# A change to a kernel

A Trainium2 kernel in raw Bass. Each change is traced through the code before it is run; then its result is given, and at the end why.

## The inputs

From the reference program:

~~~python
D_MODEL = 1024
BATCH = 1
SEQ = 512
DEPTH = 1
D_CONV = D_MODEL
CONV_A_WIDTH = 3
EXPAND = 2
D_INNER = EXPAND * D_MODEL
HEAD_DIM = 64
N_HEADS = D_INNER // HEAD_DIM
N_GROUPS = 4
D_STATE = 128
SSD_CONV_WIDTH = 4
CHUNK = 128
D_XBC = D_INNER + 2 * N_GROUPS * D_STATE
D_FF = 2816
FFN_CONV_WIDTH = 3
N_IN = 2 * D_MODEL + 3 * D_CONV + D_INNER + D_XBC + N_HEADS
EPS = 1e-5
DT_MIN = 1e-3
DT_MAX = 1e-1
HGRN_KDIM = 128
HGRN_VDIM = 128
HGRN_HEADS = D_MODEL // HGRN_KDIM
HGRN_WIDTH = HGRN_HEADS * HGRN_KDIM
GLA_CHUNK = 64
SG_CHUNK = 128
SG_GROUP_CH = 128
SG_GROUPS = D_MODEL // SG_GROUP_CH
SG_WIDTH = SG_GROUPS * SG_GROUP_CH
IN_SPLITS = (HGRN_WIDTH, HGRN_WIDTH, HGRN_WIDTH, HGRN_WIDTH, HGRN_WIDTH,
             SG_WIDTH, SG_WIDTH, SG_WIDTH, D_MODEL, D_MODEL)
IN_WIDTH = 5 * HGRN_WIDTH + 3 * SG_WIDTH + 2 * D_MODEL
RMS_EPS = 1e-6
LN_EPS = 1e-5
LB_FLOOR = 1e-20
_drawn_inputs = setup_inputs
def setup_inputs(seed=0):
    out = dict(first_inputs(seed))
    for name, value in second_inputs(seed + 1).items():
        if name != "x":
            out[name + "_2"] = value
    return out
def setup_inputs(seed=0):
    import zlib
    import numpy as np
    out = dict(_drawn_inputs(seed))
    spreads = {}
    factors = {'ssd_conv_b': 3.712,
     'd_skip': 7.921,
     'ssd_norm_w': 5.303,
     'norm_ffn_w': 3.828,
     'ffn_conv_b': 5.904,
     'gnorm_w_2': 4.373,
     'ln_w_2': 6.084,
     'ln_b_2': 30.778,
     'b_s_2': 2.825}
    for name, (base, spread) in spreads.items():
        noise = np.random.default_rng([zlib.crc32(name.encode()), seed]).standard_normal(out[name].shape)
        drawn = base * np.exp(spread * noise) if base else spread * noise
        out[name] = __import__('jax').numpy.asarray(drawn.astype(out[name].dtype))
    for name, factor in factors.items():
        out[name] = (out[name] * factor).astype(out[name].dtype)
    return out
~~~

## The kernel

This version passes the check below. Parts that the changes do not touch are left out, as marked.

~~~python
from contextlib import ExitStack
import numpy as np
import concourse.bass as bass
from concourse import mybir
P = 128
T = 512
D = 1024
KT = D // P
D_INNER = 2 * D
HEADS = 32
HEAD_DIM = 64
GROUPS = 4
D_STATE = 128
D_XBC = D_INNER + 2 * GROUPS * D_STATE
D_FF = 2816
FT = D_FF // P
NCH = T // P
# ... lines 18 to 27 left out
LOG_SET = "natural_log_exp_and_others"
# ... lines 29 to 33 left out
GATE_A, GATE_S, B_A, C_A, V_A, Z, XBC = np.cumsum([0, D, D, D, D, D, D_INNER]).tolist()
DT = XBC + D_XBC
Q2, FF2, FB2, I2, GA2, U2, V2, GB2, MA2, MB2 = (D * k for k in range(10))
PARAMS = [
    ("norm_mix_w", KT), ("conv_a_w", 3 * KT), ("ssd_conv_w", 4 * D_XBC // P), ("ssd_conv_b", D_XBC // P),
    ("dt_bias", 1), ("a_log", 1), ("d_skip", D_INNER // P), ("ssd_norm_w", D_INNER // P),
    ("norm_ffn_w", KT), ("ffn_conv_w", 3 * FT), ("ffn_conv_b", FT), ("final_norm_w", KT),
    ("norm_w_2", KT), ("lower_bounds_2", 2 * KT), ("gnorm_w_2", 1), ("ln_w_2", KT), ("ln_b_2", KT),
    ("final_norm_w_2", KT),
# ... lines 43 to 48 stand in the diff
        keys += [("conv_c", j), ("conv_v", j), ("conv_b", j)]
# ... lines 50 to 61 stand in the diff
    keys += [("down", j, part) for j in range(KT) for part in range(3)]
    return keys
PROLOGUE = ([("v", j) for j in range(KT)] + [("f", 0), ("b", 0), ("q", 0), ("i", 0), ("u", 0), ("u", 1)])
FILL = [
# ... lines 66 to 75 left out
VISIT = [
# ... lines 77 to 101 left out
NLEV = len(LEVEL_STEP)
# ... lines 103 to 128 left out
def stream():
    keys = first_stream() + PROLOGUE
    for h in range(KT):
        keys += head_blocks(h)
    keys += [("pa", j) for j in range(KT)] + [("out", j) for j in range(KT)]
    return keys
STREAM = stream()
AT = {k: n for n, k in enumerate(STREAM)}
# ... lines 137 to 147 stand in the diff
    ctx = ExitStack()
    with ctx:
        base = [-(-nc.sbuf_base // 64) * 64]
        def place(name, shape, dtype, at):
            return nc.alloc_sbuf_tensor_at(name, shape, dtype, offset=at)
        def fixed(name, shape, dtype):
            size = int(np.prod(shape[1:])) * (1 if dtype == U8 else 4)
            at = base[0]
            base[0] += -(-size // 64) * 64
            return place(name, shape, dtype, at)
        def sem(name):
            return ctx.enter_context(nc.semaphore(name))
# ... lines 160 to 169 left out
        cst = fixed("cst", [P, 5, P], F32)
        ident, ones, upper = cst[:, 0], cst[:, 1], cst[:, 2]
        identR = fixed("identR", [P, P], F32R)
        masks = fixed("masks", [P, len(LEVELS), T], U8)
        tok_at = base[0]
        tok = fixed("tok", [P, 3, NCH, HEADS], F32)
        decay_b = fixed("decay_b", [P, NCH, HEADS], F32)
        acum_at = base[0]
# ... lines 178 to 184 stand in the diff
        sums = fixed("sums", [P, T], F32)
        F = base[0]
        K = 1024
        def pcol(name, k=0):
            return par[:, PCOL[name] + k:PCOL[name] + k + 1]
        M = place("M", [P, KT, T], F32, F)
# ... lines 191 to 193 left out
        Y = place("Y", [P, 2 * KT, T], F32, F + 16 * K)
        m_high = place("m_high", [P, KT, T], F32R, F + 16 * K)
        m_low = place("m_low", [P, KT, T], F32R, F + 32 * K)
        t0 = F + 48 * K
        stage = place("stage", [P, 2, 3, T], F32, t0)
        conv_p = place("conv_p", [P, T], F32, t0 + 12 * K)
# ... lines 200 to 219 stand in the diff
        h1_raw = place("h1_raw", [P, T], F32, F + 88 * K)
        h1_conv = place("h1_conv", [P, T], F32, F + 90 * K)
        h3_raw = place("h3_raw", [P, T], F32, F + 92 * K)
        sq = place("sq", [P, 2, T], F32, F + 96 * K)
        sq_b = place("sq_b", [P, 2, T], F32, F + 100 * K)
        scaled = place("scaled", [P, 2, T], F32, F + 104 * K)
# ... lines 226 to 230 left out
        def here(name, shape, dtype=F32):
            at = zone[0]
# ... lines 233 to 270 left out
        side = ps[ACCS:]
        landed = [sem(f"landed{s}") for s in range(RAW_RING)]
        hi_done, lo_done, block_done = sem("hi_done"), sem("lo_done"), sem("block_done")
        acc_free = [sem(f"acc_free{s}") for s in range(ACCS)]
        s_par, s_cst, s_masks, s_out = sem("s_par"), sem("s_cst"), sem("s_masks"), sem("s_out")
        s_x = [sem(f"s_x{k}") for k in range(KT // 2)]
        vstep, astep = sem("vstep"), sem("astep")
        s_init, s_fin = sem("s_init"), sem("s_fin")
        n_sq, n_odd, n_sum, n_stat, n_root, n_prod = (sem(f"norm_{k}") for k in "sq odd sum stat root prod".split())
        n_scaled, n_high, s_split = sem("norm_scaled"), sem("norm_high"), sem("s_split")
# ... lines 281 to 291 stand in the diff
        lb_a, lb_v = sem("lb_a"), sem("lb_v")
        v_sum, v_cent, v_sq, v_added, v_rstd = (sem(f"ln_{k}") for k in "sum cent sq added rstd".split())
        visit = sem("visit")
        mx_scaled, mx_biased, mx_split = sem("mix_scaled"), sem("mix_biased"), sem("mix_split")
        t_done, t_free, f4_done, f4_free = sem("turn_done"), sem("turn_free"), sem("fourth_done"), sem("fourth_free")
        g_soft, g_log, g_low = sem("gate_soft"), sem("gate_log"), sem("gate_low")
        x_diff, x_exp, x_pair, x_mm, x_put = (sem(f"hg_{k}") for k in "diff exp pair mm put".split())
        e_key, e_tot, e_exp, e_mul = (sem(f"edge_{k}") for k in "key tot exp mul".split())
        o_mm, o_sq, o_rstd, o_taken, ya_split, n_split = (
            sem(k) for k in "o_mm o_sq o_rstd o_taken ya_split n_split".split())
# ... lines 302 to 313 left out
        def bank(key):
            return ps[TILE[key] % ACCS]
        def wait_block(eng, key):
            eng.wait_ge(block_done, AT[key] + 1)
        def wait_taken(eng, key):
            eng.wait_ge(acc_free[TILE[key] % ACCS], TILE[key] // ACCS + 1)
        def give(ins, key):
            ins.then_inc(acc_free[TILE[key] % ACCS], 1)
        def wait_for(eng, s, count):
            if count > 0:
                eng.wait_ge(s, count)
# ... lines 325 to 338 left out
        def _(pe):
            def wblock(key, moving, k0=0, k1=KT, first=0, at=0, start=True, stop=True, ready=None):
                xh, xl = moving
                n = AT[key]
                acc = bank(key)
                if k0 == first:
                    if start:
                        wait_for(pe, acc_free[TILE[key] % ACCS], TILE[key] // ACCS)
                    pe.wait_ge(lo_done, n + 1)
                for k in range(k0, k1):
                    if ready:
                        pe.wait_ge(ready[0], ready[1] + k + 1)
                    for j, (w, x) in enumerate(((w_high[:, n % HI_RING], xh), (w_high[:, n % HI_RING], xl),
                                                (w_low[:, n % RAW_RING], xh))):
                        ins = pe.matmul(acc[:], w[:, k], x[:, at + k],
                                        start=start and k == first and j == 0,
# ... lines 355 to 361 stand in the diff
                xh, xl = moving
                for k in range(KT):
                    pe.wait_ge(ready, base + k + 1)
                    for key in (first, second):
# ... lines 366 to 374 stand in the diff
                        pe.wait_ge(n_sum, summed)
                    pe.matmul(side[part][:], ones, total[:], start=True, stop=False)
                for part, (total, last) in enumerate(((sums, sq), (sums_b, sq_b))[:2 if both else 1]):
                    if part == 0:
                        pe.wait_ge(n_sq, squared)
                    pe.matmul(side[part][:], ones, last[:, (KT - 1) % 2], start=False, stop=True).then_inc(n_stat, 1)
            def turn(use, src, chunks):
                wait_for(pe, t_free, TURN[use])
# ... lines 383 to 388 left out
            U = (u_high, u_low)
# ... lines 390 to 408 left out
            for j in range(3):
                for c in range(NCH):
                    k = j * NCH + c
                    pe.transpose(side[0][:, k * HEADS:(k + 1) * HEADS], dtw[:, j, c * P:(c + 1) * P],
                                 cst[0:HEADS, 0, 0:HEADS])
            pe.matmul(side[1][:, 0:NCH * HEADS], cst[0:HEADS, 1], dsmall[:, 1],
                      start=True, stop=True).then_inc(d_turned, 1)
# ... lines 416 to 489 stand in the diff
            for j in range(FT):
                if j == 0:
                    pair_blocks(("up1", j), ("up3", j), U, s_split, KT)
                else:
                    wblock(("up1", j), U)
                    wblock(("up3", j), U)
            for j in range(KT):
                for part in range(3):
                    k0 = 0 if part < 2 else 3 * KT - FT
                    at = part * KT if part < 2 else FT - KT
                    wblock(("down", j, part), (f_high, f_low), k0=k0, first=k0, at=at, start=part == 0, stop=part == 2,
                           ready=None if j else (f_split, at))
# ... lines 502 to 508 left out
            def level(h, n):
                at = NLEV * h + n
                pe.wait_ge(x_pair, at + 1)
                wait_for(pe, x_put, at - 1)
                for c in range(NCH):
                    cs = slice(c * P, (c + 1) * P)
                    ins = pe.matmul(side[at % 2][:, cs], XL[:, at % 3, 0, cs], XL[:, at % 3, 1, cs], start=True, stop=True)
                ins.then_inc(x_mm, 1)
            def state(h, d):
# ... lines 518 to 534 left out
            def output(h):
# ... lines 536 to 539 left out
                for c in range(NCH):
                    cs = slice(c * P, (c + 1) * P)
# ... lines 542 to 584 left out
            for h in range(KT):
                blocks = head_blocks(h)
                steps = half_steps(h)
                for c, key in enumerate(blocks):
                    moving = (b_high, b_low) if key[0] == "pb" else U
# ... lines 590 to 602 left out
        def _(act):
# ... lines 604 to 610 left out
            def ahead(key):
                high(AT[key] + AHEAD)
            def evac(key, out, func=ACT.Copy, rows=P, **kw):
                wait_block(act, key)
                give(act.activation(out, bank(key)[0:rows], func, **kw), key)
# ... lines 616 to 653 left out
            act.activation(dtw[:, 4], dtw[:, 4], ACT.Ln, bias=1.0).then_inc(d_ln, 1)
            act.activation(dsmall[:, 0, 0:1], par[0:HEADS, PCOL["a_log"]:PCOL["a_log"] + 1], ACT.Exp).then_inc(d_ln, 1)
            act.wait_ge(d_acum, 1)
            act.activation(dtw[:, 2], dtw[:, 2], ACT.Exp).then_inc(d_exp, 1)
            act.activation(dsmall[:, 0, 4:8], dtw[:, 1, P - 1::P], ACT.Exp).then_inc(d_exp, 1)
            for j in range(KT):
                ahead(("gate_a", j))
# ... lines 661 to 700 stand in the diff
                    act.preload_act_table_set(LOG_SET)
                else:
                    square(0, j - 1, X[:, j - 1])
# ... lines 704 to 936 left out
        def _(dve):
# ... lines 938 to 945 left out
            def ahead(key):
                low(AT[key] + AHEAD)
            def split(value, high, lowp, done):
                link(cp(high, value))
                tt(lowp, value, high.bitcast(F32), ALU.subtract).then_inc(done, 1)
            def causal(out, x, taps, bias=None):
                if bias is None:
                    link(ts(out, x, taps[-1], None, ALU.mult))
                else:
                    link(ts(out, x, taps[-1], bias, ALU.mult, ALU.add))
                for s in range(1, len(taps)):
                    ins = stt(out[:, s:], x[:, :T - s], taps[-1 - s], out[:, s:], ALU.mult, ALU.add)
                    if s < len(taps) - 1:
                        link(ins)
                return ins
# ... lines 961 to 992 left out
            for j in range(KT):
                st = stage[:, j % 2]
# ... lines 995 to 1027 left out
            cp(decay_b[:].rearrange("p c h -> p (c h)"), side[1][:, 0:NCH * HEADS]).then_inc(d_tok, 1)
            for j in range(KT):
                key = ("a_out", j)
                ahead(key)
                wait_block(dve, key)
# ... lines 1033 to 1154 stand in the diff
                wait_taken(dve, key)
                dve.sem_inc(x_added, 1)
                if j < 2:
                    return
# ... lines 1159 to 1169 left out
            for j in range(FT):
                ahead(("up1", j))
                wait_taken(dve, ("up1", j))
                taps = [pcol("ffn_conv_w", k * FT + j) for k in range(3)]
# ... lines 1174 to 1292 left out
                def add_square(k):
                    dve.wait_ge(v_sq, k + 1)
                    if k == 1:
                        tt(mixed[:], ln_sq[0], ln_sq[1], ALU.add).then_inc(v_added, 2)
                    elif k:
                        dve.wait_ge(v_added, k)
                        tt(mixed[:], mixed[:], ln_sq[k % 2], ALU.add).then_inc(v_added, 1)
# ... lines 1300 to 1331 left out
            def states(h, d):
                dve.wait_ge(f4_done, FOURTH[("state", h, d)] + 1)
                dve.wait_ge(e_tot, h + 1)
                order = (0, 1, 2) if d == 0 else (2, 1, 0)
                for k, n in enumerate(order):
                    st = side[4][:, n * P:(n + 1) * P]
                    if k == 0:
                        ins = cp(Sd[:, d, n], st)
                    else:
                        c = n if d == 0 else n + 1
                        ins = stt(Sd[:, d, n], Sd[:, d, order[k - 1]], dtot[:, d, c:c + 1], st, ALU.mult, ALU.add)
                    if k < 2:
                        link(ins)
                ins.then_inc(f4_free, 1)
# ... lines 1346 to 1467 left out
    def cut(m, at, k0=0):
        return m[k0 * P:(k0 + KT) * P, at:at + P].reshape(KT, P, P).transpose(1, 0, 2)
    first = dict(conv_c=C_A, conv_v=V_A, conv_b=B_A, gate_a=GATE_A, gate_s=GATE_S, ssd_b=XBC + D_INNER,
                 ssd_c=XBC + D_INNER + GROUPS * D_STATE, ssd_x=XBC, ssd_z=Z)
    second = dict(q=Q2, f=FF2, b=FB2, i=I2, ga=GA2, u=U2, v=V2, gb=GB2, ma=MA2, mb=MB2)
# ... lines 1473 to 1524 left out
~~~

## The check

Each version is built for the chip and then run in the instruction-level simulator with its race detector on. The run must end, and the outputs must be finite and agree with the reference within bounds. A version can fail by a data race, a semaphore race, a deadlock, NaN or inf, wrong values, a read of memory that it has not written, or a refusal by the build. The simulator fills memory that was never written with NaN and refuses most reads of bytes that still belong to an earlier tile.

## Change 1, to the kernel above

~~~diff
--- before.py
+++ after.py
@@ -43,6 +43,23 @@
 ]
 PCOL = dict(zip([n for n, _ in PARAMS], np.cumsum([0] + [c for _, c in PARAMS]).tolist()))
 NPAR = sum(c for _, c in PARAMS)
+SSD_ZONE = []
+for _g in range(GROUPS):
+    SSD_ZONE += [("ssd_b", _g), ("ssd_c", _g)]
+    SSD_ZONE += [("ssd_x", 4 * _g + _j) for _j in range(4)] + [("ssd_z", 4 * _g + _j) for _j in range(4)]
+SSD_ZONE += [("gate_s", _j) for _j in range(KT)]
+TEN = 10
+TAKE = {12: 0, 14: 1, 17: 2, 18: 3}
+S_OUT = [("s_out", 0, 0), ("s_out", 1, 0), ("s_out", 0, 1), ("s_out", 1, 1)]
+S_OUT += [("s_out", _j, _half) for _j in range(2, KT) for _half in range(2)]
+def third_uses():
+    out = []
+    for g in range(GROUPS):
+        if g >= 2:
+            out += [("stat", g - 2)]
+        out += [("b", g), ("cb", g)] + [("x", g, j) for j in range(4)] + [("state", g)]
+    return {k: n for n, k in enumerate(out + [("stat", 2), ("stat", 3)])}
+THIRD = third_uses()
 def first_stream():
     keys = []
     for j in range(KT):
@@ -50,12 +67,7 @@
     keys += [("dt", 0)]
     keys += [("gate_a", j) for j in range(KT)]
     keys += [("a_out", j) for j in range(KT)]
-    for g in range(GROUPS):
-        keys += [("ssd_b", g), ("ssd_c", g)]
-        keys += [("ssd_x", 4 * g + j) for j in range(4)]
-        keys += [("ssd_z", 4 * g + j) for j in range(4)]
-    keys += [("gate_s", j) for j in range(KT)]
-    keys += [("s_out", j, half) for j in range(KT) for half in range(2)]
+    keys += SSD_ZONE + S_OUT
     keys += [("o", j) for j in range(KT)]
     for j in range(FT):
         keys += [("up1", j), ("up3", j)]
@@ -137,11 +149,9 @@
 NBLK = len(STREAM)
 assert len(AT) == NBLK
 def tiles():
-    out, t = {}, -1
+    order, out = {}, {}
     for k in STREAM:
-        if len(k) == 2 or k[2] == 0:
-            t += 1
-        out[k] = t
+        out[k] = order.setdefault(k[:2], len(order))
     return out
 TILE = tiles()
 def build(nc, x_in, wall, par_in, consts_in, masks_in, ws_in, bs_in, spill, out):
@@ -178,7 +188,6 @@
         acum_high = fixed("acum_high", [HEADS, T], F32R)
         acum_low = fixed("acum_low", [HEADS, T], F32R)
         ws_t = place("ws_t", [P, KT, P], F32, acum_at)
-        pick = fixed("pick", [HEADS, 2, HEADS // GROUPS], F32R)
         lbc = fixed("lbc", [P, 6, 2 * KT], F32)
         eps = fixed("eps", [P, 4], F32)
         w_both = fixed("w_both", [P, KT], F32)
@@ -200,20 +209,18 @@
         conv_o = place("conv_o", [P, T], F32, t0 + 14 * K)
         dtw = place("dtw", [HEADS, 8, T], F32, t0 + 22 * K)
         dsmall = place("dsmall", [HEADS, 2, NCH * HEADS], F32, t0 + 38 * K)
-        raw_x = place("raw_x", [P, 2, T], F32, t0)
-        Bc = place("Bc", [P, T], F32, t0 + 4 * K)
-        Cc = place("Cc", [P, T], F32, t0 + 6 * K)
-        Btok = place("Btok", [P, NCH, P], F32, t0 + 8 * K)
-        CBm = place("CBm", [P, NCH, P], F32, t0 + 10 * K)
-        xs = place("xs", [P, 2, T], F32, t0 + 12 * K)
-        xdt = place("xdt", [P, NCH, T], F32, t0 + 16 * K)
-        xdec = place("xdec", [P, NCH - 1, T], F32, t0 + 24 * K)
-        seg = place("seg", [P, 2, T], F32, t0 + 30 * K)
-        cexp = place("cexp", [P, 2, T], F32, t0 + 34 * K)
-        gsum = place("gsum", [P, GROUPS, T], F32, t0 + 38 * K)
-        sig_s = place("sig_s", [P, KT, T], F32, t0)
-        groot = place("groot", [P, GROUPS, T], F32, t0 + 16 * K)
-        y_high = place("y_high", [P, 2 * KT, T], F32R, t0 + 16 * K)
+        y_high = place("y_high", [P, 2 * KT, T], F32R, t0)
+        Bc = place("Bc", [P, T], F32, t0)
+        Cc = place("Cc", [P, 2, T], F32, t0 + 2 * K)
+        CBm = place("CBm", [P, 2, NCH, P], F32, t0 + 6 * K)
+        xdt = place("xdt", [P, NCH, T], F32, t0 + 10 * K)
+        xdec = place("xdec", [P, NCH - 1, T], F32, t0 + 18 * K)
+        seg = place("seg", [P, 2, T], F32, t0 + 24 * K)
+        cexp = place("cexp", [P, 2, T], F32, t0 + 28 * K)
+        zs = place("zs", [P, 4, T], F32, t0 + 32 * K)
+        gsum = place("gsum", [P, GROUPS, T], F32, t0 + 40 * K)
+        Btok = place("Btok", [P, NCH, P], F32, t0 + 48 * K)
+        sig_s = place("sig_s", [P, KT, T], F32, t0 + 48 * K)
         y_low = place("y_low", [P, 2 * KT, T], F32R, act_at)
         f_high = place("f_high", [P, FT, T], F32R, F)
         f_low = place("f_low", [P, FT, T], F32R, F + 44 * K)
@@ -281,11 +288,12 @@
         a_used, a_split = sem("a_used"), sem("a_split")
         d_ln, d_acum, d_exp, d_done, d_turned, d_tok = (
             sem(f"dt_{k}") for k in "ln acum exp done turned tok".split())
-        c_ready, c_used, c_silu = sem("conv_ready"), sem("conv_used"), sem("conv_silu")
-        s_turned, s_cb, s_taken = sem("ssd_turned"), sem("ssd_cb"), sem("ssd_taken")
-        s_scaled, s_pick = sem("ssd_scaled"), sem("ssd_pick")
+        c_tap, c_silu = sem("conv_tap"), sem("conv_silu")
+        s3_done, s3_free, st_done, st_taken, s_scaled = (
+            sem(f"ssd_{k}") for k in "third third_free state state_taken scaled".split())
         s_seg, s_min, s_exp, s_mat, s_y, s_ytaken = (sem(f"ssd_{k}") for k in "seg min exp mat y ytaken".split())
-        g_sq, g_stat, g_root, y_split, m_split = (sem(k) for k in "g_sq g_stat g_root y_split m_split".split())
+        z_done, y_gated, g_sq, g_sum, g_root = (sem(k) for k in "z_done y_gated g_sq g_sum g_root".split())
+        y_normed, y_cast, y_split, m_split = (sem(k) for k in "y_normed y_cast y_split m_split".split())
         f_conv, f_silu, f_used, f_split = (sem(f"mlp_{k}") for k in "conv silu used split".split())
         x_added, x_scaled = sem("x_added"), sem("x_scaled")
         s_ws, s_spill, s_back = sem("s_ws"), sem("s_spill"), sem("s_back")
@@ -355,7 +363,7 @@
                                         stop=stop and k == KT - 1 and j == 2)
                 if k1 == KT:
                     ins.then_inc(block_done, 1)
-            def pair_blocks(first, second, moving, ready, base):
+            def pair_blocks(first, second, moving, ready, base, stop=True, between=None):
                 for key in (first, second):
                     wait_for(pe, acc_free[TILE[key] % ACCS], TILE[key] // ACCS)
                     pe.wait_ge(lo_done, AT[key] + 1)
@@ -366,9 +374,12 @@
                         n = AT[key]
                         for j, (w, x) in enumerate(((w_high[:, n % HI_RING], xh), (w_high[:, n % HI_RING], xl),
                                                     (w_low[:, n % RAW_RING], xh))):
-                            ins = pe.matmul(bank(key)[:], w[:, k], x[:, k], start=k == 0 and j == 0, stop=k == KT - 1 and j == 2)
+                            ins = pe.matmul(bank(key)[:], w[:, k], x[:, k], start=k == 0 and j == 0,
+                                            stop=stop and k == KT - 1 and j == 2)
                         if k == KT - 1:
                             ins.then_inc(block_done, 1)
+                    if between and k == KT // 2:
+                        between()
             def stat(summed, squared, both=False):
                 for part, (total, last) in enumerate(((sums, sq), (sums_b, sq_b))[:2 if both else 1]):
                     if part == 0:
@@ -416,74 +427,84 @@
             pe.wait_ge(a_split, KT)
             for j in range(KT):
                 wblock(("a_out", j), (a_high, a_low))
-            def ssd_group(g):
-                turned = [8 * g]
-                def turn_ssd(src, silu):
-                    pe.wait_ge(c_silu, 6 * g + silu + 1)
-                    wait_for(pe, s_taken, turned[0])
-                    for c in range(NCH):
-                        ins = pe.transpose(side[3][:, c * P:(c + 1) * P], src[:, c * P:(c + 1) * P], ident)
-                    ins.then_inc(s_turned, 1)
-                    turned[0] += 1
-                def seg_rows(h):
-                    wait_for(pe, s_exp, 16 * g + 2 * h - 2)
-                    for n, part in enumerate((acum_high, acum_low)):
-                        ins = pe.matmul(side[h % 2][:], pick[:, g % 2, h:h + 1].to_broadcast([HEADS, P]), part[:],
-                                        start=n == 0, stop=n == 1)
-                    ins.then_inc(s_seg, 1)
-                def head_y(h):
-                    rows = slice(HEAD_DIM * (h % 2), HEAD_DIM * (h % 2) + HEAD_DIM)
-                    hs = slice(h * HEAD_DIM, (h + 1) * HEAD_DIM)
-                    if h % 2 == 0:
-                        wait_for(pe, s_ytaken, 4 * g + h // 2)
-                    pe.wait_ge(s_mat, 16 * g + 2 * h + 2)
-                    for c in range(NCH):
-                        cs = slice(c * P, (c + 1) * P)
-                        ins = pe.matmul(side[2][rows, cs], xdt[:, c, hs], seg[:, h % 2, cs], start=True, stop=c == 0)
-                        if c:
-                            ins = pe.matmul(side[2][rows, cs], xdec[:, c - 1, hs], cexp[:, h % 2, cs],
-                                            start=False, stop=True)
-                    ins.then_inc(s_y, 1)
-                wblock(("ssd_b", g), U)
-                wblock(("ssd_c", g), U)
-                wblock(("ssd_x", 4 * g), U)
-                turn_ssd(Bc, 0)
+            def third(use):
+                wait_for(pe, s3_free, THIRD[use])
+                return side[3]
+            def turn_ssd(use, src, silu):
+                pe.wait_ge(c_silu, silu + 1)
+                bank3 = third(use)
+                for c in range(NCH):
+                    ins = pe.transpose(bank3[:, c * P:(c + 1) * P], src[:, c * P:(c + 1) * P], ident)
+                ins.then_inc(s3_done, 1)
+            def products(g):
                 pe.wait_ge(c_silu, 6 * g + 2)
-                wait_for(pe, s_ytaken, 4 * g)
+                bank3 = third(("cb", g))
                 for c in range(NCH):
                     cs = slice(c * P, (c + 1) * P)
-                    ins = pe.matmul(side[2][:, cs], Bc[:, cs], Cc[:, cs], start=True, stop=True)
-                ins.then_inc(s_cb, 1)
-                for j in range(4):
-                    wblock(("ssd_x", 4 * g + j + 1) if j < 3 else ("ssd_z", 4 * g), U)
-                    turn_ssd(xs[:, j % 2], 2 + j)
-                pe.wait_ge(s_pick, g + 1)
-                seg_rows(0)
-                seg_rows(1)
+                    ins = pe.matmul(bank3[:, cs], Bc[:, cs], Cc[:, g % 2, cs], start=True, stop=True)
+                ins.then_inc(s3_done, 1)
+            def new_states(g):
+                pe.wait_ge(s_scaled, 4 * g + 4)
+                pe.wait_ge(s3_free, THIRD[("b", g)] + 1)
                 for c in range(NCH - 1):
-                    pe.wait_ge(s_scaled, 4 * g + 4)
-                    wait_for(pe, s_taken, turned[0])
-                    pe.matmul(side[3][:], Btok[:, c], xdec[:, c], start=True, stop=True).then_inc(s_turned, 1)
-                    turned[0] += 1
-                for j in range(3):
-                    wblock(("ssd_z", 4 * g + j + 1), U)
-                    for h in (2 * j, 2 * j + 1):
-                        head_y(h)
-                    for h in (2 * j + 2, 2 * j + 3):
-                        seg_rows(h)
-                for h in (6, 7):
-                    head_y(h)
-            for g in range(GROUPS):
-                ssd_group(g)
-            for g in range(GROUPS):
-                pe.wait_ge(g_sq, GROUPS)
-                pe.matmul(side[g][:], ones, gsum[:, g], start=True, stop=True).then_inc(g_stat, 1)
-            for j in range(KT):
-                wblock(("gate_s", j), U)
-            for j in range(KT):
-                for half in range(2):
-                    wblock(("s_out", j, half), (y_high, y_low), at=half * KT, start=half == 0, stop=half == 1,
-                           ready=None if j else (y_split, half * KT))
+                    if c == 0:
+                        pe.matmul(third(("state", g))[:], Btok[:, c], xdec[:, c], start=True, stop=True).then_inc(s3_done, 1)
+                    else:
+                        wait_for(pe, s_ytaken, 4 * (g - 1) + 2 + c)
+                        pe.matmul(side[2 * c][:], Btok[:, c], xdec[:, c], start=True, stop=True).then_inc(st_done, 1)
+            def seg_rows(g, h):
+                n = 8 * g + h
+                wait_for(pe, s_exp, 2 * n - 2)
+                for k, part in enumerate((acum_high, acum_low)):
+                    ins = pe.matmul(side[h % 2][:], identR[0:HEADS, n:n + 1].to_broadcast([HEADS, P]), part[:],
+                                    start=k == 0, stop=k == 1)
+                ins.then_inc(s_seg, 1)
+            def head_y(g, h):
+                n, j = 8 * g + h, h // 2
+                rows = slice(HEAD_DIM * (h % 2), HEAD_DIM * (h % 2) + HEAD_DIM)
+                hs = slice(h * HEAD_DIM, (h + 1) * HEAD_DIM)
+                if h % 2 == 0:
+                    if j < 2:
+                        pe.wait_ge(st_taken, 2 * g + 2)
+                    else:
+                        pe.wait_ge(s_ytaken, 4 * g + j - 1)
+                pe.wait_ge(s_mat, 2 * n + 2)
+                y = side[2 if j % 2 == 0 else 4]
+                for c in range(NCH):
+                    cs = slice(c * P, (c + 1) * P)
+                    ins = pe.matmul(y[rows, cs], xdt[:, c, hs], seg[:, h % 2, cs], start=True, stop=c == 0)
+                    if c:
+                        ins = pe.matmul(y[rows, cs], xdec[:, c - 1, hs], cexp[:, h % 2, cs],
+                                        start=False, stop=True)
+                ins.then_inc(s_y, 1)
+            def group_sum(g):
+                pe.wait_ge(g_sum, 3 * g + 3)
+                pe.matmul(third(("stat", g))[:], ones, gsum[:, g], start=True, stop=True).then_inc(s3_done, 1)
+            def after(g, i):
+                if 10 <= i <= 17:
+                    head_y(g, i - 10)
+                if 8 <= i <= 15:
+                    seg_rows(g, i - 8)
+                if i == 2:
+                    turn_ssd(("b", g), Bc, 6 * g)
+                if i == 3:
+                    products(g)
+                if 4 <= i <= 7:
+                    turn_ssd(("x", g, i - 4), Y[:, 4 * g + i - 4], 6 * g + 2 + i - 4)
+                if i == 8:
+                    new_states(g)
+                if i == 20:
+                    group_sum(g)
+            for n, key in enumerate(SSD_ZONE):
+                wblock(key, U)
+                for g in range(GROUPS):
+                    after(g, n - TEN * g)
+            pair_blocks(("s_out", 0, 0), ("s_out", 1, 0), (y_high, y_low), y_split, 0, stop=False,
+                        between=lambda: group_sum(GROUPS - 1))
+            for key in S_OUT[2:]:
+                half = key[2]
+                wblock(key, (y_high, y_low), at=half * KT, start=half == 0, stop=half == 1,
+                       ready=(y_split, KT) if key[1] == 0 else None)
             for j in range(KT):
                 wblock(("o", j), (m_high, m_low), ready=None if j else (m_split, 0))
             stat(KT - 1, KT // 2 + KT)
@@ -661,40 +682,107 @@
                 evac(("gate_a", j), M[:, j], ACT.Sigmoid)
             for j in range(KT):
                 ahead(("a_out", j))
-            def ssd_group(g):
-                def silu(e):
-                    act.wait_ge(c_ready, 6 * g + e + 1)
-                    t = (Bc[:], Cc[:], xs[:, 0], xs[:, 1], xs[:, 0], xs[:, 1])[e]
-                    act.activation(t, t, ACT.Silu).then_inc(c_silu, 1)
-                def head(h):
-                    act.wait_ge(s_seg, 8 * g + h + 1)
-                    wait_for(act, s_y, 8 * g + h - 1)
-                    act.activation(cexp[:, h % 2], side[h % 2][:], ACT.Exp).then_inc(s_exp, 1)
-                    act.wait_ge(s_min, 8 * g + h + 1)
-                    act.activation(seg[:, h % 2], seg[:, h % 2], ACT.Exp).then_inc(s_exp, 1)
-                keys = ([("ssd_b", g), ("ssd_c", g)] + [("ssd_x", 4 * g + j) for j in range(4)]
-                        + [("ssd_z", 4 * g + j) for j in range(4)])
-                for c, key in enumerate(keys):
-                    ahead(key)
-                    if 1 <= c <= 6:
-                        silu(c - 1)
-                    wait_for(act, c_used, 10 * g + c - 1)
-                    evac(key, raw_x[:, c % 2], ACT.Copy if c < 6 else ACT.Silu)
-                    if c >= 6:
-                        head(2 * (c - 6))
-                        head(2 * (c - 6) + 1)
-            for g in range(GROUPS):
-                ssd_group(g)
-            for g in range(GROUPS):
-                act.wait_ge(g_stat, g + 1)
-                act.activation(groot[:, g], side[g][:], ACT.Sqrt, scale=1.0 / (D_INNER // GROUPS),
-                               bias=eps[:, 0:1]).then_inc(g_root, 1)
-            for j in range(KT):
-                ahead(("gate_s", j))
-                evac(("gate_s", j), sig_s[:, j], ACT.Sigmoid)
-            for j in range(KT):
-                for half in range(2):
-                    ahead(("s_out", j, half))
+            table = [""]
+            def roots_table():
+                if table[0] != LOG_SET:
+                    act.preload_act_table_set(LOG_SET)
+                    table[0] = LOG_SET
+            def conv_place(g, e):
+                return (Bc[:], Cc[:, g % 2])[e] if e < 2 else Y[:, 4 * g + e - 2]
+            def conv_key(g, e):
+                return (("ssd_b", g), ("ssd_c", g))[e] if e < 2 else ("ssd_x", 4 * g + e - 2)
+            def first_tap(g, e):
+                xt = g + (2 * KT if e == 0 else 2 * KT + GROUPS) if e < 2 else 4 * g + (e - 2)
+                wait_block(act, conv_key(g, e))
+                if e == 0 and g:
+                    act.wait_ge(s3_done, THIRD[("cb", g - 1)] + 1)
+                if e == 1 and g > 1:
+                    act.wait_ge(s_mat, 16 * (g - 1))
+                act.activation(conv_place(g, e), bank(conv_key(g, e))[:], ACT.Identity,
+                               scale=pcol("ssd_conv_w", xt + 3 * (D_XBC // P)),
+                               bias=pcol("ssd_conv_b", xt)).then_inc(c_tap, 1)
+            def conv_silu(g, e):
+                wait_taken(act, conv_key(g, e))
+                act.activation(conv_place(g, e), conv_place(g, e), ACT.Silu).then_inc(c_silu, 1)
+                table[0] = "silu"
+            def head_exp(g, h):
+                n = 8 * g + h
+                roots_table()
+                act.wait_ge(s_seg, n + 1)
+                wait_for(act, s_y, n - 1)
+                act.activation(cexp[:, h % 2], side[h % 2][:], ACT.Exp).then_inc(s_exp, 1)
+                act.wait_ge(s_min, n + 1)
+                act.activation(seg[:, h % 2], seg[:, h % 2], ACT.Exp).then_inc(s_exp, 1)
+            def group_square(g, j):
+                act.wait_ge(y_gated, 4 * g + j + 1)
+                act.activation(zs[:, j] if j else gsum[:, g], Y[:, 4 * g + j], ACT.Square).then_inc(g_sq, 1)
+            def group_root(g):
+                roots_table()
+                act.wait_ge(s3_done, THIRD[("stat", g)] + 1)
+                act.activation(gsum[:, g], side[3][:], ACT.Ln, scale=1.0 / (D_INNER // GROUPS),
+                               bias=eps[:, 0:1]).then_inc(s3_free, 1)
+                act.wait_ge(s3_free, THIRD[("stat", g)] + 1)
+                act.activation(gsum[:, g], gsum[:, g], ACT.Exp, scale=-0.5).then_inc(g_root, 1)
+            def gate_z(g, j):
+                if g:
+                    if j:
+                        act.wait_ge(g_sum, 3 * (g - 1) + j)
+                    else:
+                        act.wait_ge(y_gated, 4 * (g - 1) + 1)
+                wait_block(act, ("ssd_z", 4 * g + j))
+                ins = act.activation(zs[:, j], bank(("ssd_z", 4 * g + j))[:], ACT.Silu)
+                give(ins, ("ssd_z", 4 * g + j))
+                table[0] = "silu"
+            def beside(g, i):
+                if i == 3:
+                    act.wait_ge(s3_done, THIRD[("b", g)] + 1)
+                    if g:
+                        act.wait_ge(st_done, 2 * g)
+                    act.activation(Btok[:].rearrange("p c t -> p (c t)"), side[3][:], ACT.Copy).then_inc(s3_free, 1)
+                if i - 1 in TAKE:
+                    group_square(g, TAKE[i - 1])
+                if 9 <= i <= 16:
+                    head_exp(g, i - 9)
+                if i == 21:
+                    group_root(g)
+                if 7 <= i <= 10:
+                    gate_z(g, i - 7)
+            for n, key in enumerate(SSD_ZONE):
+                ahead(key)
+                own, e = n // TEN, n % TEN - 1
+                if own < GROUPS and 0 <= e < 6:
+                    first_tap(own, e)
+                for g in range(GROUPS):
+                    beside(g, n - TEN * g)
+                if key[0] == "gate_s" and key[1] > 0:
+                    if key[1] == 1:
+                        act.wait_ge(st_done, 2 * GROUPS)
+                    evac(("gate_s", key[1] - 1), sig_s[:, key[1] - 1], ACT.Sigmoid)
+                    table[0] = "sigmoid"
+                if own < GROUPS and 0 <= e < 6:
+                    conv_silu(own, e)
+            def cast_y(k):
+                act.wait_ge(y_normed, k + 1)
+                if k == 0:
+                    act.wait_ge(s_y, HEADS)
+                act.activation(y_high[:, k], Y[:, k], ACT.Copy).then_inc(y_cast, 1)
+            for m, key in enumerate(S_OUT):
+                ahead(key)
+                if m == 0:
+                    group_square(GROUPS - 1, 2)
+                    for k in range(2):
+                        cast_y(k)
+                    group_square(GROUPS - 1, 3)
+                    for k in range(2, 8):
+                        cast_y(k)
+                    evac(("gate_s", KT - 1), sig_s[:, KT - 1], ACT.Sigmoid)
+                    table[0] = "sigmoid"
+                if m == 1:
+                    for k in range(8, 12):
+                        cast_y(k)
+                    group_root(GROUPS - 1)
+                    for k in range(12, 16):
+                        cast_y(k)
             for j in range(KT):
                 ahead(("o", j))
                 if j == 0:
@@ -1033,122 +1121,133 @@
                 wait_taken(dve, ("gate_a", j))
                 give(tt(M[:, j], M[:, j], bank(key)[:], ALU.mult), key)
             dve.wait_ge(d_tok, 1)
-            def ssd_group(g):
-                taken = [8 * g]
-                def conv(e, key):
-                    xt = g + (2 * KT if e == 0 else 2 * KT + GROUPS) if e < 2 else 4 * g + (e - 2)
-                    out = (Bc[:], Cc[:], xs[:, 0], xs[:, 1], xs[:, 0], xs[:, 1])[e]
-                    wait_taken(dve, key)
-                    taps = [pcol("ssd_conv_w", xt + k * (D_XBC // P)) for k in range(4)]
-                    link(causal(out, raw_x[:, e % 2], taps, pcol("ssd_conv_b", xt)))
-                    dve.sem_inc(c_used, 1)
-                    dve.sem_inc(c_ready, 1)
-                def took(ins):
-                    ins.then_inc(s_taken, 1)
-                    taken[0] += 1
-                    dve.wait_ge(s_taken, taken[0])
-                def turned():
-                    dve.wait_ge(s_turned, taken[0] + 1)
-                def take_x(j):
-                    dve.wait_ge(c_silu, 6 * g + 2 + j + 1)
-                    link(ts(Y[:, 4 * g + j], xs[:, j % 2], pcol("d_skip", 4 * g + j), None, ALU.mult))
-                    turned()
-                    src = side[3][:].rearrange("p (c h d) -> p c h d", c=NCH, d=HEAD_DIM)
-                    for which, dst, n in ((2, xdec, NCH - 1), (0, xdt, NCH)):
-                        for c in range(n):
-                            h0 = 8 * g + 2 * j
-                            ins = tt(dst[:, c, j * P:(j + 1) * P].rearrange("p (h d) -> p h d", d=HEAD_DIM),
-                                     src[:, c], tok[:, which, c, h0:h0 + 2].rearrange("p (h o) -> p h o", o=1).to_broadcast([P, 2, HEAD_DIM]),
-                                     ALU.mult)
-                            if which == 2 and c == n - 1:
-                                ins.then_inc(s_scaled, 1)
-                    took(ins)
-                def head(h):
-                    dve.wait_ge(s_exp, 16 * g + 2 * h + 1)
-                    wait_for(dve, s_y, 8 * g + h - 1)
-                    for c in range(NCH):
-                        cs = slice(c * P, (c + 1) * P)
-                        ins = ts(seg[:, h % 2, cs], side[h % 2][:, cs], tok[:, 1, c, 8 * g + h:8 * g + h + 1], 0.0, ALU.subtract, ALU.min)
-                    ins.then_inc(s_min, 1)
-                    tt(cexp[:, h % 2], cexp[:, h % 2], Cc[:], ALU.mult).then_inc(s_mat, 1)
-                    dve.wait_ge(s_exp, 16 * g + 2 * h + 2)
-                    tt(seg[:, h % 2], seg[:, h % 2], CBm[:].rearrange("p c t -> p (c t)"), ALU.mult).then_inc(s_mat, 1)
-                def take_y(j):
-                    dve.wait_ge(s_y, 8 * g + 2 * j + 2)
-                    y = Y[:, 4 * g + j]
-                    tt(y, y, side[2][:], ALU.add).then_inc(s_ytaken, 1)
-                    dve.wait_ge(s_ytaken, 4 * g + j + 1)
-                    wait_taken(dve, ("ssd_z", 4 * g + j))
-                    z = raw_x[:, j % 2]
-                    link(tt(y, y, z, ALU.mult))
-                    link(tt(z, y, y, ALU.mult))
-                    if j == 0:
-                        ins = cp(gsum[:, g], z)
-                    else:
-                        ins = tt(gsum[:, g], gsum[:, g], z, ALU.add)
-                    ins.then_inc(c_used, 1)
-                    dve.wait_ge(c_used, 10 * g + 6 + j + 1)
-                keys = ([("ssd_b", g), ("ssd_c", g)] + [("ssd_x", 4 * g + j) for j in range(4)]
-                        + [("ssd_z", 4 * g + j) for j in range(4)])
-                for c, key in enumerate(keys):
-                    ahead(key)
-                    if c == 0:
-                        wait_for(dve, s_y, 8 * g)
-                        cp(pick[:, g % 2], identR[0:HEADS, 8 * g:8 * g + 8].bitcast(F32)).then_inc(s_pick, 1)
-                    if 4 <= c <= 6:
-                        take_x(c - 4)
-                    if c < 6:
-                        conv(c, key)
-                    if c == 2:
-                        turned()
-                        took(cp(Btok[:].rearrange("p c t -> p (c t)"), side[3][:]))
-                        dve.wait_ge(s_cb, g + 1)
-                        link(tt(CBm[:], side[2][:].rearrange("p (c t) -> p c t", c=NCH),
-                                cst[:, 2:3].to_broadcast([P, NCH, P]), ALU.mult))
-                    if c == 6:
-                        take_x(3)
-                        for k in range(NCH - 1):
-                            turned()
-                            st = xdec[:, k]
-                            if k == 0:
-                                took(cp(st, side[3][:]))
-                                continue
-                            w = decay_b[:, k, 8 * g:8 * g + 8]
-                            link(tt(st.rearrange("p (h d) -> p h d", d=HEAD_DIM),
-                                    xdec[:, k - 1].rearrange("p (h d) -> p h d", d=HEAD_DIM),
-                                    w.rearrange("p (h o) -> p h o", o=1).to_broadcast([P, 8, HEAD_DIM]), ALU.mult))
-                            took(tt(st, st, side[3][:], ALU.add))
-                    if c >= 6:
-                        head(2 * (c - 6))
-                        head(2 * (c - 6) + 1)
-                        if c >= 7:
-                            take_y(c - 7)
-                take_y(3)
-                dve.sem_inc(g_sq, 1)
-            for g in range(GROUPS):
-                ssd_group(g)
-            for j in range(KT):
-                ahead(("gate_s", j))
-                g = j // 2
-                if j % 2 == 0:
-                    dve.wait_ge(g_root, g + 1)
-                    link(dve.reciprocal(groot[:, g], groot[:, g]))
-                for k in (2 * j, 2 * j + 1):
-                    link(stt(Y[:, k], Y[:, k], pcol("ssd_norm_w", k), groot[:, g], ALU.mult, ALU.mult))
-            wait_block(dve, ("gate_s", KT - 1))
-            for k in range(2 * KT):
-                split(Y[:, k], y_high[:, k], y_low[:, k], y_split)
-            dve.wait_ge(y_split, 2 * KT)
-            for j in range(KT):
-                ahead(("s_out", j, 0))
-                key = ("s_out", j, 1)
+            def conv(g, e):
+                key = (("ssd_b", g), ("ssd_c", g))[e] if e < 2 else ("ssd_x", 4 * g + e - 2)
+                xt = g + (2 * KT if e == 0 else 2 * KT + GROUPS) if e < 2 else 4 * g + (e - 2)
+                out = (Bc[:], Cc[:, g % 2])[e] if e < 2 else Y[:, 4 * g + e - 2]
+                dve.wait_ge(c_tap, 6 * g + e + 1)
+                for s in range(1, 4):
+                    ins = stt(out[:, s:], bank(key)[:, :T - s], pcol("ssd_conv_w", xt + (3 - s) * (D_XBC // P)),
+                              out[:, s:], ALU.mult, ALU.add)
+                    if s < 3:
+                        link(ins)
+                give(ins, key)
+            def take_x(g, j):
+                dve.wait_ge(s3_done, THIRD[("x", g, j)] + 1)
+                if g:
+                    dve.wait_ge(s_y, 8 * (g - 1) + 2 * j + 2)
+                src = side[3][:].rearrange("p (c h d) -> p c h d", c=NCH, d=HEAD_DIM)
+                h0 = 8 * g + 2 * j
+                for which, dst, n in ((2, xdec, NCH - 1), (0, xdt, NCH)):
+                    ins = tt(dst[:, 0:n, j * P:(j + 1) * P].rearrange("p c (h d) -> p c h d", d=HEAD_DIM), src[:, 0:n],
+                             tok[:, which, 0:n, h0:h0 + 2].rearrange("p c (h o) -> p c h o", o=1).to_broadcast([P, n, 2, HEAD_DIM]),
+                             ALU.mult)
+                    ins.then_inc(s_scaled if which == 2 else s3_free, 1)
+            def states(g):
+                heads = slice(8 * g, 8 * g + 8)
+                dve.wait_ge(s3_done, THIRD[("state", g)] + 1)
+                cp(xdec[:, 0], side[3][:]).then_inc(s3_free, 1)
+                dve.wait_ge(s3_free, THIRD[("state", g)] + 1)
+                for k in range(1, NCH - 1):
+                    dve.wait_ge(st_done, 2 * g + k)
+                    link(tt(xdec[:, k].rearrange("p (h d) -> p h d", d=HEAD_DIM),
+                            xdec[:, k - 1].rearrange("p (h d) -> p h d", d=HEAD_DIM),
+                            decay_b[:, k, heads].rearrange("p (h o) -> p h o", o=1).to_broadcast([P, 8, HEAD_DIM]), ALU.mult))
+                    tt(xdec[:, k], xdec[:, k], side[2 * k][:], ALU.add).then_inc(st_taken, 1)
+                    dve.wait_ge(st_taken, 2 * g + k)
+            def differences(g, h):
+                n = 8 * g + h
+                dve.wait_ge(s_exp, 2 * n + 1)
+                wait_for(dve, s_y, n - 1)
+                for c in range(NCH):
+                    cs = slice(c * P, (c + 1) * P)
+                    ins = ts(seg[:, h % 2, cs], side[h % 2][:, cs], tok[:, 1, c, n:n + 1], 0.0, ALU.subtract, ALU.min)
+                ins.then_inc(s_min, 1)
+            def into_c(g, h):
+                dve.wait_ge(s_exp, 2 * (8 * g + h) + 1)
+                tt(cexp[:, h % 2], cexp[:, h % 2], Cc[:, g % 2], ALU.mult).then_inc(s_mat, 1)
+            def into_cb(g, h):
+                dve.wait_ge(s_exp, 2 * (8 * g + h) + 2)
+                tt(seg[:, h % 2], seg[:, h % 2], CBm[:, g % 2].rearrange("p c t -> p (c t)"), ALU.mult).then_inc(s_mat, 1)
+            def take_y(g, j):
+                dve.wait_ge(s_y, 8 * g + 2 * j + 2)
+                y = Y[:, 4 * g + j]
+                stt(y, y, pcol("d_skip", 4 * g + j), side[2 if j % 2 == 0 else 4][:], ALU.mult, ALU.add).then_inc(s_ytaken, 1)
+                dve.wait_ge(s_ytaken, 4 * g + j + 1)
+                wait_taken(dve, ("ssd_z", 4 * g + j))
+                tt(y, y, zs[:, j], ALU.mult).then_inc(y_gated, 1)
+            def add_square(g, j):
+                dve.wait_ge(g_sq, 4 * g + j + 1)
+                if j > 1:
+                    dve.wait_ge(g_sum, 3 * g + j - 1)
+                tt(gsum[:, g], gsum[:, g], zs[:, j], ALU.add).then_inc(g_sum, 1)
+            def norm_row(k):
+                dve.wait_ge(g_root, k // 4 + 1)
+                dve.wait_ge(y_gated, k + 1)
+                stt(Y[:, k], Y[:, k], pcol("ssd_norm_w", k), gsum[:, k // 4], ALU.mult, ALU.mult).then_inc(y_normed, 1)
+            def beside(g, i):
+                if 10 <= i <= 17:
+                    into_cb(g, i - 10)
+                if 9 <= i <= 16:
+                    differences(g, i - 9)
+                    into_c(g, i - 9)
+                if i in TAKE:
+                    take_y(g, TAKE[i])
+                if i == 4:
+                    dve.wait_ge(s3_done, THIRD[("cb", g)] + 1)
+                    tt(CBm[:, g % 2], side[3][:].rearrange("p (c t) -> p c t", c=NCH),
+                       cst[:, 2:3].to_broadcast([P, NCH, P]), ALU.mult).then_inc(s3_free, 1)
+                    dve.wait_ge(s3_free, THIRD[("cb", g)] + 1)
+                if 5 <= i <= 8:
+                    take_x(g, i - 5)
+                if i == 9:
+                    states(g)
+                if 1 <= i <= 6:
+                    conv(g, i - 1)
+                if i - 1 in TAKE and TAKE[i - 1]:
+                    add_square(g, TAKE[i - 1])
+                rows = {27: (0, 1), 28: (2, 3)} if g < 2 else {22: (0,), 23: (1,), 25: (2,), 26: (3,)}
+                for k in rows.get(i, ()):
+                    norm_row(4 * g + k)
+            for n, key in enumerate(SSD_ZONE):
                 ahead(key)
-                wait_block(dve, key)
-                give(tt(sums[:], sig_s[:, j], bank(key)[:], ALU.mult), key)
-                wait_taken(dve, key)
-                link(tt(M[:, j], M[:, j], sums[:], ALU.add))
-                split(M[:, j], m_high[:, j], m_low[:, j], m_split)
-                dve.wait_ge(m_split, j + 1)
+                for g in range(GROUPS):
+                    beside(g, n - TEN * g)
+            def split_y(k):
+                dve.wait_ge(y_cast, k + 1)
+                tt(y_low[:, k], Y[:, k], y_high[:, k].bitcast(F32), ALU.subtract).then_inc(y_split, 1)
+            last = GROUPS - 1
+            for m, key in enumerate(S_OUT):
+                if m == 0:
+                    take_y(last, 3)
+                ahead(key)
+                if m == 0:
+                    wait_block(dve, ("gate_s", KT - 1))
+                    add_square(last, 2)
+                    for k in range(4):
+                        split_y(k)
+                    add_square(last, 3)
+                    for k in range(4, 8):
+                        split_y(k)
+                if m == 1:
+                    for k in range(8, 12):
+                        split_y(k)
+                    norm_row(12)
+                    for k in range(12, 16):
+                        if k < 15:
+                            norm_row(k + 1)
+                        split_y(k)
+                    dve.wait_ge(y_split, 2 * KT)
+                if key[2] == 0 or key[1] == 0:
+                    continue
+                for j in (0, 1) if key[1] == 1 else (key[1],):
+                    done = ("s_out", j, 1)
+                    wait_block(dve, done)
+                    give(tt(sums[:], sig_s[:, j], bank(done)[:], ALU.mult), done)
+                    wait_taken(dve, done)
+                    link(tt(M[:, j], M[:, j], sums[:], ALU.add))
+                    split(M[:, j], m_high[:, j], m_low[:, j], m_split)
+                    dve.wait_ge(m_split, j + 1)
             def residual(n, j, key, x, both=False):
                 wait_block(dve, key)
                 give(tt(x[:, j], x[:, j], bank(key)[:], ALU.add), key)
~~~

### Trace

1. Diff, in order.
 - `SSD_ZONE`, `TAKE`, `S_OUT`, `THIRD`: stream order changes; side[3] gets numbered uses.
 - `tiles()`: tile by first appearance of `k[:2]`.
 - `pick` is removed; the SSD buffers move; `sig_s` is now at t0+48K and `y_high` at t0.
 - Semaphores are renamed, 13 old names to 16 new.
 - `pair_blocks` gains `stop` and `between`.
 - PE, ACT and DVE: the SSD groups become a 48-trip pipeline, then the `S_OUT` tail.

2. Tiles. The order is (0,0), (1,0), (0,1), (1,1). With `order.setdefault(k[:2], len(order))`, (0,1) returns to tile T and (1,1) to T+1. The pair opens both with `stop=False`; the second halves use `start=half == 0`, so False, and add. T needs gate_s 5 released, T+1 needs gate_s 6, and (2,0) needs gate_s 7: evacuated at ACT trips n=46, n=47 and m=0. Consistent.

3. Layout. In KiB from t0: Bc 0-2, Cc 2-6, CBm 6-10, xdt 10-18, xdec 18-24, seg 24-28, cexp 28-32, zs 32-40, gsum 40-48, Btok 48-50, sig_s 48-64, y_high 0-32. Could `y_high` overwrite live operands? `cast_y(0)` waits `s_y >= HEADS` (32), the last reader of xdt, xdec, seg and cexp; Cc and CBm reads precede s_mat, hence s_y. Could `sig_s[0]` overwrite Btok? `act.wait_ge(st_done, 2 * GROUPS)` is 8, met after the last matmul reading Btok. sig_s ends at F+112K; printed tiles near it (`sq`, `scaled`) belong to norms outside the zone. The homes of `act_at` and lines 226-230 are left out. `y_low` at `act_at` is written only after `wait_block(dve, ("gate_s", KT - 1))`, as before.

4. First reuse of early memory. ACT now writes Bc over `stage`, which DVE read. `first_tap(0,0)` waits for block ssd_b; PE issues that after a_out, behind `pe.wait_ge(a_split, KT)`, a DVE increment. PE matmuls complete in program order, so the reads are past.

5. side[3]. THIRD is b0 0, cb0 1, x 2-5, state0 6, b1 7 ... state1 13, stat0 14, b2 15 ... state2 21, stat1 22, b3 23 ... state3 29, stat2 30, stat3 31. PE emits b at trip 10g+2, cb at +3, x at +4..7, state at +8, stat at +20. stat0 falls at n=20, after state1 at n=18 and before b2 at n=22; stat2 at n=40 follows state3 at n=38. Emission agrees with numbering. Each use has one s3_done, and one s3_free: ACT for b and stat, DVE for cb, x (on `which` 0) and state. Each use waits for all earlier frees, so increments from two engines form a chain; no wait can be met by the wrong one.

6. Conv. ACT writes `w3*x + b` through Identity and increments c_tap; DVE waits `6g+e+1`, adds taps 3-s for s=1,2,3 with `link` between, and `give`s the bank; `conv_silu` waits for that. ACT and DVE never read the bank together. Bc reuse waits for cb(g-1). Cc[g%2] for g=2 waits s_mat 16, all eight heads of group 0. Tap columns equal the removed ones. Y is not read unwritten: silu precedes the transposes.

7. Heads, n=8g+h. seg_rows is at PE i=8+h, head_exp and differences at i=9+h, into_cb and head_y at i=10+h. seg_rows waits s_exp 2n-2, so both exponentials of head n-2 are done, and differences(n-2) came before. s_mat runs C0, CB0, C1, CB1: at i=10 into_cb(0) precedes into_c(1), so 2n+2 is exact. Group g ends at i=17; group g+1 starts differences at g's i=19. No overlap.

8. State banks. c=1 writes side[2] after s_ytaken 4(g-1)+3, and c=2 side[4] after 4(g-1)+4; for g=0 these are -1 and 0, skipped. head_y for j=0,1 waits st_taken 2g+2; j=2 waits 4g+1, j=3 waits 4g+2. Can new_states(1) at n=18 hang on take_y(0,3)? That DVE step at n=18 needs s_y 8, head_y(0,7) at PE n=17, already issued. It proceeds. DVE overwrites xdec[0] after s3_done and xdec[k] after st_done 2g+k, so PE has read them. take_x(g,j) waits s_y 8(g-1)+2j+2, the pair reading those columns.

9. zs and gsum. gate_z(g,0) waits for row 0 of the previous group to be gated; j>0 waits g_sum 3(g-1)+j, past the add of zs[j]. Square 0 goes straight to gsum, adds 1-3 count 3g+1..3g+3, and group_sum waits 3g+3. The root is exp(-0.5 ln(mean+eps)), with s3_free waited between the two ACT steps. It equals the reciprocal of the old root.

10. End of zone, n=47. For g=3 this is i=17: take_y(3,2), into_cb 7 and head_y 7 are in; take 3 and squares and adds 2 and 3 fall outside. The tail supplies all of them at m=0. Rows 8-11 are normalised at n=42, 43, 45, 46; rows 12-15 at m=1. Nothing is dropped or doubled.

11. Is the tail a cycle? PE pair k=4 needs y_split 5; DVE issues add_square(3,3) after split 3 and before split 4, so g_sum 12 is met when `between` runs after k=4. ACT casts 0-7 in m=0, enough for both pair blocks to finish. ACT's group_root(3) comes after casts 8-11; DVE's split of 8-11 precedes norm_row(12), which waits for it. norm_row(k+1) precedes split(k). No cycle shows. HI_RING and AHEAD are left out; a slot wait on the preceding block is met by m=0 alone.

12. m_high and m_low overlay Y. The first m split is at m=3, after `dve.wait_ge(y_split, 2 * KT)`; every Y reader on ACT was awaited through y_cast or g_sq. Closed.

13. Operands. take_x has three free dimensions per operand; the Trainium skill on VectorE scalar operands lists tensor_tensor with 3-D patterns, and on SBUF gives partitions their own dimension, so it fits. One PSUM input per DVE op, as the PSUM page asks. `identR[0:HEADS, n:n+1]` broadcast replaces the same form from `pick`; its writer is left out, but the old DVE copy read those columns at this stage.

14. Weighing. No certain fault was found. The riskiest new access is `y_high` over the live SSD operands, closed by `act.wait_ge(s_y, HEADS)`; the residue is the unseen neighbours of sig_s and the ring depths. Forecast: a pass.

Verdict before the run: it passes the check (chance of passing: 78 in 100).

### Result

The version passed the check. It also gave the right result on a Trainium2 chip.

## Why change 1 passed

A near version failed with a data race:

~~~text
PsumBankConflict: PSUM bank conflict (core 0): DVE READ(bank3) and the earlier Activation READ(bank3) both use PSUM bank 3, partitions 0-31, and nothing orders them: the earlier instruction is Activation instruction #122 and engine DVE is only synchronized with Activation instructions through #121.
Prior Instruction I-9835 : ACT Activation wait:S[ssd_seg]>=1 out=[dt.float32@cexp_87_set:[[1024, 128], [1, 512]]] in=[dt.float32@bank3_set:[[512, 128], [1, 512]], 0, 1, 0] func=ActivationFunctionType.Exp  update:S[ssd_exp]++1
[cut]
~~~

From that version to this one:

~~~diff
--- before.py
+++ after.py
@@ -770,4 +770,5 @@
                 ahead(key)
                 if m == 0:
+                    group_square(GROUPS - 1, 2)
                     for k in range(2):
                         cast_y(k)
@@ -1157,5 +1158,5 @@
             def differences(g, h):
                 n = 8 * g + h
-                dve.wait_ge(s_seg, n + 1)
+                dve.wait_ge(s_exp, 2 * n + 1)
                 wait_for(dve, s_y, n - 1)
                 for c in range(NCH):
@@ -1223,4 +1224,5 @@
                 if m == 0:
                     wait_block(dve, ("gate_s", KT - 1))
+                    add_square(last, 2)
                     for k in range(4):
                         split_y(k)
~~~

For head n both ACT and DVE read the same bank, `side[h % 2]`: ACT in `act.activation(cexp[:, h % 2], side[h % 2][:], ACT.Exp)`, DVE in the four `ts(seg[...], side[h % 2][:, cs], ...)`. Both are reads, but the Trainium skill's page on PSUM counts ScalarE-read against VectorE-read on one bank and quadrant as a collision, so an order is needed even though no data depends on it.

Here `dve.wait_ge(s_exp, 2 * n + 1)` supplies it. Heads 0 to n-1 raise `s_exp` by 2n, and the increment to 2n+1 sits on head n's `cexp` activation itself, so DVE starts only when ACT has finished reading. ACT's second Exp reads `seg`, not PSUM, and waits for `s_min`, so the order does not become a cycle.

The near version waited with `s_seg, n + 1`, the same PE increment that releases ACT. The message matches for head 0: ACT waiting `S[ssd_seg]>=1`, output `cexp`, input bank 3, against a DVE read of bank 3 that nothing orders after ACT instruction #122. The next PE write of that bank, for head n+2, waits `s_exp` at 2n+2 and so follows both reads. The other lines that differ, `group_square(GROUPS - 1, 2)` and `add_square(last, 2)`, supply a square and an add that the near version lacked; without them `add_square(last, 3)` would wait for counts that never come, a separate fault that this message does not report. The rule comes from the skill page and the message. This version's chip result was right; no chip result of the near version is shown.

The trace in hindsight. The forecast was right. The recount of the 31-ended `THIRD` numbering, the `s_mat` order, the `st_done` total of 8 and the tail's y_split 5 all agree with the code.

Steps 5 to 11 carry the pass, but the place the near run exposes was not closed. Step 7 treats bank reuse by PE and the head counts, and never asks whether `head_exp` and `differences` read `side[h % 2]` together; step 6 asks that only for the conv banks.

Step 2 rests on an unprinted `ACCS`, step 4 on an unprinted increment of `a_split`, step 11 on the unprinted ring depth. The pass settles those doubts for the simulator, and the right chip result shows no harm in that run.

To carry over. When ACT and DVE both read one PSUM bank and quadrant after the same PE increment, check that the second reader waits for something that shows the first read finished, such as an increment carried by the first reader's own instruction, since two reads also collide.
